# A change to a kernel

A Trainium2 kernel in raw Bass. Each change is traced through the code before it is run; then its result is given, and at the end why.

## The inputs

From the reference program:

~~~python
D_MODEL = 1024
BATCH = 1
SEQ = 1024
DEPTH = 1
CHUNK = 64
N_META = 16
HEAD_DIM = 64
SB_HEADS = 8
SWA_HEADS = 8
SWA_KV_HEADS = 2
SWA_GROUP = SWA_HEADS // SWA_KV_HEADS
SB_WIDTH = SB_HEADS * HEAD_DIM
SWA_WIDTH = SWA_HEADS * HEAD_DIM
SWA_KV_WIDTH = SWA_KV_HEADS * HEAD_DIM
MIX_WIDTH = SB_WIDTH + SWA_WIDTH
IN_WIDTH = 3 * SB_WIDTH + SWA_WIDTH + 2 * SWA_KV_WIDTH
IN_SPLITS = (SB_WIDTH, 2 * SB_WIDTH, 3 * SB_WIDTH, 3 * SB_WIDTH + SWA_WIDTH,
             3 * SB_WIDTH + SWA_WIDTH + SWA_KV_WIDTH)
SB_BLOCK = 128
WINDOW = 128
WINDOW_CHUNKS = WINDOW // CHUNK
ROPE_THETA = 10000.0
PEER_HEADS = 8
PEER_N_KEYS = 128
PEER_N_EXPERTS = PEER_N_KEYS * PEER_N_KEYS
PEER_KEY_DIM = 128
PEER_HALF = PEER_KEY_DIM // 2
PEER_TOPK = 16
PEER_TOKEN_BLOCK = 128
RMS_EPS = 1e-6
kernel_name = 'hybrid_stickbreak_swa_sink_peer_block'
_drawn_inputs = setup_inputs
def setup_inputs(seed: int = 0) -> dict:
    key = jax.random.key(seed)
    ks = jax.random.split(key, 16)
    f32 = jnp.float32
    nrm = lambda k, shape, s: jax.random.normal(k, shape, f32) * s
    return {
        'x': nrm(ks[0], (BATCH, SEQ, D_MODEL), 1.0),
        'meta_tokens': nrm(ks[1], (N_META, D_MODEL), 1.0),
        'ln_mix': 1.0 + nrm(ks[2], (DEPTH, D_MODEL), 0.02),
        'w_in': nrm(ks[3], (DEPTH, D_MODEL, IN_WIDTH), D_MODEL ** -0.5),
        'sb_out_norm': 1.0 + nrm(ks[4], (DEPTH, SB_WIDTH), 0.02),
        'swa_out_norm': 1.0 + nrm(ks[5], (DEPTH, SWA_WIDTH), 0.02),
        'sinks': nrm(ks[6], (DEPTH, SWA_HEADS), 0.5),
        'w_out': nrm(ks[7], (DEPTH, MIX_WIDTH, D_MODEL), MIX_WIDTH ** -0.5),
        'ln_ffn': 1.0 + nrm(ks[8], (DEPTH, D_MODEL), 0.02),
        'peer_query': nrm(ks[9], (DEPTH, D_MODEL, PEER_HEADS * PEER_KEY_DIM), D_MODEL ** -0.5),
        'peer_sub_keys': nrm(ks[10], (DEPTH, PEER_HEADS, 2, PEER_N_KEYS, PEER_HALF), PEER_HALF ** -0.5),
        'expert_u': nrm(ks[11], (DEPTH, PEER_N_EXPERTS, D_MODEL), D_MODEL ** -0.5),
        'expert_v': nrm(ks[12], (DEPTH, PEER_N_EXPERTS, D_MODEL), 0.1),
        'final_norm': 1.0 + nrm(ks[13], (D_MODEL,), 0.02),
    }
def setup_inputs(seed=0):
    import zlib
    import numpy as np
    out = dict(_drawn_inputs(seed))
    spreads = {}
    factors = {'sb_out_norm': 17.387,
     'swa_out_norm': 16.875,
     'sinks': 8.0,
     'ln_ffn': 30.244,
     'final_norm': 7.559}
    for name, (base, spread) in spreads.items():
        noise = np.random.default_rng([zlib.crc32(name.encode()), seed]).standard_normal(out[name].shape)
        drawn = base * np.exp(spread * noise) if base else spread * noise
        out[name] = __import__('jax').numpy.asarray(drawn.astype(out[name].dtype))
    for name, factor in factors.items():
        out[name] = (out[name] * factor).astype(out[name].dtype)
    return out
~~~

## The kernel

This version passes the check below. Parts that the changes do not touch are left out, as marked.

~~~python
from contextlib import ExitStack
import numpy as np
import concourse.bass as bass
from concourse import mybir
F32 = mybir.dt.float32
U32 = mybir.dt.uint32
ALU = mybir.AluOpType
ACT = mybir.ActivationFunctionType
AX = mybir.AxisListType
P = 128
D = 1024
SEQ = 1024
META = 16
HD = 64
HEADS = 8
PAIRS = HEADS // 2
DC = D // P
NT = SEQ // P
L = SEQ + META
QKW = 3 * P
VW = HEADS * HD + P
# ... lines 22 to 26 left out
QSCALE = HD ** -0.5
NKEYS = 128
NEXP = NKEYS * NKEYS
TOPK = 16
PH = 8
K = PH * TOPK
NEG = -1e30
NB = 8
GRP = 2
NG = K // GRP
HALF = P // GRP
# ... lines 38 to 44 left out
GW = 2 * P
# ... lines 46 to 49 left out
FIRST_UNITS = [(p, j) for c in (0, 2) for j in (1, 0, NT) for p in (c, c + 1)]
FIRST_AT = 12
# ... lines 52 to 64 left out
def unit_base(b, first):
    return since(len(FIRST_UNITS), lambda f: len(LATE[f][1]), b, first)
def add_base(b, first):
    return since(sum(j < NT for _, j in FIRST_UNITS), lambda f: sum(j < NT for _, j in LATE[f][1]), b, first)
def out_base(b, first):
    return since(0, lambda f: LATE[f][1][-1][0] + 1, b, first)
def loads_of(f, m, units=None):
    return sum(1 + (j == NT) for _, j in LATE[f][1][m:units:LKB])
def late_units(first, group):
    return [u for u, at in enumerate(LATE_AT[first]) if at == group]
def last_of(first, i):
    return max(u for u, unit in enumerate(LATE[first][1]) if unit[0] == i)
SPANS = ((0, 512), (512, 512), (SEQ, META))
KEY_PARTS = (((0, 2), (2, 6)), ((1, 3), (3, 7)))
AHEAD = 2
QA, KA, QB = range(3)
# ... lines 81 to 88 stand in the diff
TURNED = [i for i, (m, p, tb, c) in enumerate(PIECES) if m == QB]
K_PIECE = {p: i for i, (m, p, tb, c) in enumerate(PIECES) if m == KA and tb == 0}
# ... lines 91 to 98 stand in the diff
C_GAIN = C_WM + 2 * WIN
C_LNM = C_GAIN + 8
C_ID64 = C_LNM + DC
C_ALL = C_ID64 + HALF
class Own:
    def __init__(self, engine, semaphore):
        self.engine, self.semaphore, self.n = engine, semaphore, 0
    def link(self, instruction):
        self.n += 1
        instruction.then_inc(self.semaphore, 1)
        self.engine.wait_ge(self.semaphore, self.n)
    def settle(self):
        if self.n:
            self.engine.wait_ge(self.semaphore, self.n)
            self.engine.sem_clear(self.semaphore)
            self.n = 0
def block_program(nc, x, meta, w_chunks, w_v, w_kb, consts, rope_cs, w_out, sinks, ln_ffn, fnorm,
                  w_query, keys_t, experts, out):
    with ExitStack() as ctx:
        def sb(name, words):
            return ctx.enter_context(nc.sbuf_tensor(name, [P, words], F32))
        def sem(name):
            return ctx.enter_context(nc.semaphore(name))
        def scratch(name, shape):
            return nc.dram_tensor(name, shape, F32, kind="Internal").ap()
        def parts(region, sizes):
            at, views = 0, []
            for words in sizes:
                views.append(region[:, at:at + words])
                at += words
            return views
        def grid(view, a):
            return view.rearrange("p (a n) -> p a n", a=a)
        ps = ctx.enter_context(nc.psum_tensor("ps", [P, 8, 512], F32))
# ... lines 133 to 142 left out
        lnmix = cst[:, C_LNM:C_LNM + DC]
        ident64 = cst[:, C_ID64:C_ID64 + HALF]
        lnb = sb("lnb", D)
        fnb = sb("fnb", D)
# ... lines 147 to 157 stand in the diff
        wkb_v, xTc_v = parts(r_wo, [DC * P, 2 * D])
        wkb = grid(wkb_v, DC)
        xTc = xTc_v.rearrange("p (u c n) -> p u c n", u=2, c=DC)
        r_wq = sb("r_wq", DC * D)
        wq = grid(r_wq[:, :], DC)
        wv = grid(r_wq[:, 0:DC * VW], DC)
        hnrep_v = sb("hnrep", GRP * D)
        hnrep = grid(hnrep_v[:, :], GRP)
        h2cur = sb("h2cur", D)
        wchunk = [grid(view, DC) for view in (hnrep[:, 0, :], hnrep[:, 1, :], h2cur[:, :])]
# ... lines 168 to 170 left out
        gid_v = sb("gid", 2 * P)
        gid = [grid(view, GRP) for view in (gid_v[:, 0:P], gid_v[:, P:2 * P], perm)]
# ... lines 173 to 196 left out
        pos = grid(posf_v.bitcast(U32), PH)
        gates, gn3 = (g0, g1), grid(gn, PH)
        idxf3 = grid(idxf, PH)
        idx = (idx0.bitcast(U32), idx1.bitcast(U32))
        lq_v, *lkv = parts(in_v, [512] + [2 * P] * 2)
        lq = grid(lq_v, 2)
        lkv += parts(sq_v, [2 * P] * (LKB - 2))
        lsp_v, lacc_v, lo_v = parts(ssb_v, [2 * 512, 512, 512])
        lsp, lacc, lo = lsp_v.rearrange("p (u h n) -> p u h n", u=2, h=2), grid(lacc_v, 2), grid(lo_v, 2)
        lsp2_v, lw0_v = parts(qT_v, [512, 512])
        lsp3 = (lsp[:, 0, :, :], lsp[:, 1, :, :], grid(lsp2_v, 2))
        lw = (grid(lw0_v, 2), grid(lw1_v, 2))
        kbx, kbt = pT_v[:, 0:L], ssb_v[:, 0:L]
        facc = ssb_v[:, 2 * 512:4 * 512].rearrange("p (u h n) -> p u h n", u=2, h=2)
        fo = grid(qT_v[:, 512:1024], PAIRS)
# ... lines 212 to 217 stand in the diff
        r3 = small[:, 46:48]
        r4 = small[:, 48:50]
        gsum = mx
        sinkb = small[:, 50:58]
# ... lines 222 to 224 left out
        qb_dram = scratch("qb_dram", [P, PAIRS, SEQ])
        kb_dram = scratch("kb_dram", [P, KCOLS])
        vb_dram = scratch("vb_dram", [CHUNK + SEQ, P])
        oa_dram = scratch("oa_dram", [P, PAIRS, SEQ])
        lq_dram = scratch("lq_dram", [P, PAIRS, SEQ])
        lkv_dram = scratch("lkv_dram", [P, PAIRS, NT, 2 * P])
        lkm_dram = scratch("lkm_dram", [P, PAIRS, META])
        lvm_dram = scratch("lvm_dram", [META, PAIRS, P])
        consts_in, side_in, wv_in, wkb_in = sem("consts_in"), sem("side_in"), sem("wv_in"), sem("wkb_in")
        cs_in, fnb_in = sem("cs_in"), sem("fnb_in")
        x_in = [sem("x_in0"), sem("x_in1")]
        squared, scaled, turned, xT_ready = sem("squared"), sem("scaled"), sem("turned"), sem("xT_ready")
        xT_kept, v_summed, v_kept = sem("xT_kept"), sem("v_summed"), sem("v_kept")
        zeroed, k_summed, k_kept, k_turned, k_roped = (
            sem("zeroed"), sem("k_summed"), sem("k_kept"), sem("k_turned"), sem("k_roped"))
        side_out, v_out, kf_out = sem("side_out"), sem("v_out"), sem("kf_out")
        chunk_in = [sem(f"chunk_in{i}") for i in range(WB)]
        stage_out = [sem(f"stage_out{i}") for i in range(STB)]
        proj_summed, proj_kept, q_turned, q_roped = (
            sem("proj_summed"), sem("proj_kept"), sem("q_turned"), sem("q_roped"))
        oa_first, fo_out = sem("oa_first"), sem("fo_out")
        eps_set = sem("eps_set")
        lq_in, lkv_in = [sem(f"lq_in{i}") for i in range(2)], [sem(f"lkv_in{i}") for i in range(LKB)]
        lz_half, lz_ready, llog_ready, lsp_ready, ltri_done, lacc_ready, lw_ready, lw_used = (
            sem("lz_half"), sem("lz_ready"), sem("llog_ready"), sem("lsp_ready"), sem("ltri_done"),
            sem("lacc_ready"), sem("lw_ready"), sem("lw_used"))
        lo_ready, lo_out = sem("lo_ready"), [sem(f"lo_out{i}") for i in range(2)]
        wout_in, wq_in = sem("wout_in"), sem("wq_in")
        wout_scaled = sem("wout_scaled")
        tile_in, score_done, max_ready, exp_ready, p_ready = (
            sem("tile_in"), sem("score_done"), sem("max_ready"), sem("exp_ready"), sem("p_ready"))
        pt_done, pt_kept_a, pt_kept_v, ob_done, ob_ready, ssq_done, r2_ready = (
            sem("pt_done"), sem("pt_kept_a"), sem("pt_kept_v"), sem("ob_done"), sem("ob_ready"),
            sem("ssq_done"), sem("r2_ready"))
        mix_done, h2_ready, h2_squared, hn_ready = (
            sem("mix_done"), sem("h2_ready"), sem("h2_squared"), sem("hn_ready"))
        hnT_done, hnT_kept, qT_done, qT_kept, key_done, key_kept = (
            sem("hnT_done"), sem("hnT_kept"), sem("qT_done"), sem("qT_kept"), sem("key_done"),
            sem("key_kept"))
        oa_in, gate_in, gate_exp, routed = sem("oa_in"), sem("gate_in"), sem("gate_exp"), sem("routed")
        rows_in = [sem(f"rows_in{i}") for i in range(NB)]
        idx_ready, dotted, diag_ready, rows_used = (
            sem("idx_ready"), sem("dotted"), sem("diag_ready"), sem("rows_used"))
        hs_in = sem("hs_in")
        gate_in2, gate_exp2, routed2, idx_ready2 = (
            sem("gate_in2"), sem("gate_exp2"), sem("routed2"), sem("idx_ready2"))
        gid_ready = sem("gid_ready")
        h2_copied, h2_free, h3_ready, h3_squared, out_ready, out_done = (
            sem("h2_copied"), sem("h2_free"), sem("h3_ready"), sem("h3_squared"), sem("out_ready"),
            sem("out_done"))
        passed = {}
        for name in ("pe", "act", "dve", "pool", "sp"):
            passed[name] = sem("passed_" + name)
        act_own, dve_own = sem("act_own"), sem("dve_own")
        def gate(eng, name, semaphore, value):
            eng.wait_ge(semaphore, value)
            eng.sem_inc(passed[name], 1)
# ... lines 282 to 284 left out
        def _(sp_eng):
            e = sp_eng
            e.dma_start(xt[:, 0, :], x[0:P, :]).then_inc(x_in[0], 16)
            e.dma_start(cst[:, :], consts).then_inc(consts_in, 16)
            e.dma_start(xt[:, 1, :], x[P:2 * P, :]).then_inc(x_in[1], 16)
            e.dma_start(wv[:, :, :], w_v).then_inc(wv_in, 16)
            e.dma_start(wkb[:, :, :], w_kb).then_inc(wkb_in, 16)
            with nc.sync.Fori(1, NT // 2) as m:
                for u in range(2):
                    e.wait_ge(turned, 2 * m + u - 1)
                    e.dma_start(xt[:, u, :], x[bass.ds((2 * m + u) * P, P), :]).then_inc(x_in[u], 16)
            e.wait_ge(turned, NT - 1)
            e.dma_start(xt[0:META, 0, :], meta).then_inc(x_in[0], 16)
            e.dma_start(sinkb[:, :], sinks.partition_broadcast(P)).then_inc(side_in, 16)
            e.dma_start(lnb[:, :], ln_ffn.partition_broadcast(P)).then_inc(side_in, 16)
            e.dma_start(keysT[:, :, :], keys_t).then_inc(side_in, 16)
            e.wait_ge(zeroed, 1)
            e.dma_start(vb_dram[0:CHUNK, :], g1[0:CHUNK, :]).then_inc(side_out, 16)
            e.dma_start(kb_dram[:, META:META + CHUNK], g1[:, 0:CHUNK]).then_inc(side_out, 16)
            e.wait_ge(turned, NT + 1)
# ... lines 305 to 311 stand in the diff
            e.wait_ge(v_kept, NT + 1 + AHEAD)
            e.dma_start(vb_dram[CHUNK:CHUNK + SEQ, :].rearrange("(n p) c -> p n c", p=P),
                        vall[:, 0:NT, HEADS * HD:VW]).then_inc(side_out, 16)
            e.dma_start(vprev[0:META, :], vall[0:META, NT, HEADS * HD:VW]).then_inc(side_out, 16)
            for p in range(PAIRS):
                e.dma_start(lkv_dram[:, p, :, P:2 * P], vall[:, 0:NT, P * p:P * p + P]).then_inc(v_out, 16)
                e.dma_start(lvm_dram[:, p, :], vall[0:META, NT, P * p:P * p + P]).then_inc(v_out, 16)
            e.wait_ge(k_roped, 3)
            e.dma_start(kb_dram[:, META + CHUNK:KCOLS], kbx[:, 0:SEQ]).then_inc(side_out, 16)
            e.dma_start(kbcur[:, 0:META], kbx[:, SEQ:L]).then_inc(side_out, 16)
            def store_piece(i):
                m, p, tb, c = PIECES[i]
                t0 = GW * tb
                if m == QB:
                    s = STAGED.index(i)
                    e.wait_ge(q_roped, TURNED.index(i) + 1)
                    e.dma_start(qb_dram[:, p, t0:t0 + GW], stage[s % STB]).then_inc(stage_out[s % STB], 16)
                elif tb:
                    s = STAGED.index(i)
                    e.wait_ge(proj_kept, i + 1)
                    if m == QA:
                        e.dma_start(lq_dram[:, p, t0:t0 + GW], stage[s % STB]).then_inc(stage_out[s % STB], 16)
                    else:
                        e.dma_start(lkv_dram[:, p, 2 * tb:2 * tb + 2, 0:P], grid(stage[s % STB], 2)
                                    ).then_inc(stage_out[s % STB], 16)
                elif m == KA:
                    e.wait_ge(proj_kept, i + 1)
                    e.dma_start(lkv_dram[:, p, 0:2, 0:P], grid(k_first[:, p, 0:GW], 2)).then_inc(kf_out, 16)
                    e.dma_start(lkm_dram[:, p, :], k_first[:, p, GW:GW + META]).then_inc(kf_out, 16)
            def load_window(t):
                cols = bass.ds(t * P, P)
                e.dma_start(qb[:, :, :], qb_dram[:, :, cols]).then_inc(tile_in, 16)
                e.dma_start(kbcur[:, META:WIN], kb_dram[:, bass.ds(t * P + META, 3 * CHUNK)]).then_inc(tile_in, 16)
                e.dma_start(vprev[META:PREV, :], vb_dram[bass.ds(t * P, CHUNK), :]).then_inc(tile_in, 16)
                e.dma_start(vown[:, :], vb_dram[bass.ds(t * P + CHUNK, P), :]).then_inc(tile_in, 16)
            def load_first_half(t):
                e.dma_start(oa[:, :, :], oa_dram[:, :, bass.ds(t * P, P)]).then_inc(oa_in, 16)
            def load_rows(t):
                e.dma_start(hs[:, :], x[bass.ds(t * P, P), :]).then_inc(hs_in, 16)
            for s in range(NS + 2):
# ... lines 352 to 358 stand in the diff
                        store_piece(i)
                if s - 2 in PIECE_AT and PIECES[PIECE_AT[s - 2]][0] == QB:
                    store_piece(PIECE_AT[s - 2])
                if s == 7:
                    e.wait_ge(side_out, 16 * 6)
                    for m in range(STB):
# ... lines 365 to 370 stand in the diff
                if 2 <= s < 2 + DC:
                    e.dma_start(wout[:, s - 2, :], w_out[:, s - 2, :]).then_inc(wout_in, 16)
                if 2 + DC <= s < 2 + 2 * DC:
                    e.dma_start(wq[:, s - 2 - DC, :], w_query[:, s - 2 - DC, :]).then_inc(wq_in, 16)
                for p in range(PAIRS):
# ... lines 376 to 389 stand in the diff
                pairs = units[-1][0] + 1
                def pair_of(i):
                    return bass.ds(2 * (b - first) + i, 1) if first else slice(i, i + 1)
                def load_queries(i):
                    e.dma_start(lq[:, i % 2:i % 2 + 1, :], lq_dram[:, pair_of(i), GW * g:GW * g + GW]
                                ).then_inc(lq_in[i % 2], 16)
                def store_out(i):
                    gate(e, "sp", lo_ready, ob_ + i + 1)
                    e.dma_start(oa_dram[:, pair_of(i), GW * g:GW * g + GW], lo[:, i % 2:i % 2 + 1, :]
                                ).then_inc(lo_out[i % 2], 16)
                gate(e, "sp", mix_done, 4 * b + 8)
                load_queries(0)
                load_queries(1)
                for u, (i, j) in enumerate(units):
# ... lines 404 to 411 left out
                    else:
                        e.dma_start(grid(lkv[m][:, 0:META], 1), lkm_dram[:, pair_of(i), :]).then_inc(lkv_in[m], 16)
# ... lines 414 to 420 left out
                gate(e, "sp", lw_used, ub + len(units))
                load_window(b + 2)
# ... lines 423 to 425 left out
                gate(e, "sp", lo_out[0], 8 * (ob_ + pairs))
                gate(e, "sp", lo_out[1], 8 * (ob_ + pairs))
                load_first_half(b + 2)
            def store_block(b):
# ... lines 430 to 439 stand in the diff
                    e.sem_inc(h2_free, 1)
                if b < NT - 1:
                    e.wait_ge(h2_copied, b + 1)
                    load_rows(b + 1)
                if b < len(LATE_OF):
                    late_moves(b, LATE_OF[b])
                elif b + 2 < NT:
                    gate(e, "sp", mix_done, 4 * b + 8)
                    load_window(b + 2)
                    load_first_half(b + 2)
            store_block(NT - 1)
            e.wait_ge(out_done, 16 * NT)
        @block.gpsimd
        def _(pool):
# ... lines 454 to 466 stand in the diff
                if c0 + own < GW:
                    i = g.tensor_tensor(acc[:, :, c0 + own:GW], acc[:, :, c0 + own:GW], sp[:, :, c0 + own:GW], ALU.add)
                return i
            for u, (p, j) in enumerate(FIRST_UNITS):
                if j < NT:
                    r, c0, own = extent(0, j)
                    gate(pool, "pool", ltri_done, u + 1)
                    add_to(facc[:, p % 2, :, :], lsp[:, u % 2, :, :], c0, own).then_inc(lacc_ready, 1)
            def late_add(b, first, u):
                g_, units = LATE[first]
                i, j = units[u]
                if j < NT:
# ... lines 479 to 499 stand in the diff
            for b in range(NT):
                gathers_of(b, LATE_OF[b] if b < len(LATE_OF) else None)
        @block.scalar
        def _(act):
# ... lines 504 to 511 left out
            def rsqrt_mean(r, sums, n):
                log_exp_table()
                link(a.activation(r, sums, ACT.Ln, scale=1.0 / n, bias=epscol[0:r.shape[0], :]))
                return a.activation(r, r, ACT.Exp, scale=-0.5)
            act.wait_ge(eps_set, 1)
            def front(n, u, rows, m):
# ... lines 518 to 520 left out
                rsqrt_mean(nr[0:rows, u:u + 1], nssq[0:rows, u:u + 1], D).then_inc(squared, 1)
# ... lines 522 to 537 left out
            back(NT, 0, META)
            for i, (c0, w) in enumerate(SPANS):
                act.wait_ge(k_summed, i + 1)
                a.activation(kbx[:, c0:c0 + w], ps[:, i, 0:w], ACT.Copy).then_inc(k_kept, 1)
            own.settle()
            log_exp_table()
            def keep_piece(i):
                m, p, tb, c = PIECES[i]
                if tb == 0 and m != QB:
                    into = (q_first if m == QA else k_first)[:, p, :]
                else:
                    s = STAGED.index(i)
                    into = stage[s % STB]
                    if s >= STB:
# ... lines 552 to 558 stand in the diff
                a.activation(az, az, ACT.Ln, bias=1.0).then_inc(llog_ready, 1)
            def bank(u, r, c0):
                return grid(ps[0:r, Z_BANKS[u % ZB], :], 2)[:, :, c0:GW]
            def first_logs(u):
                p, j = FIRST_UNITS[u]
# ... lines 564 to 570 left out
            def first_weights(u):
                p, j = FIRST_UNITS[u]
# ... lines 573 to 592 left out
            def tile_step(step, t):
# ... lines 594 to 615 left out
                elif step == "h2sq":
                    act.wait_ge(h2_ready, t + 1)
                    link(a.activation(hnn, hs[:, :], ACT.Square, accum_out=r3[:, 0:1]))
                    rsqrt_mean(r3[:, 1:2], r3[:, 0:1], D).then_inc(h2_squared, 1)
# ... lines 620 to 627 left out
                elif step[0] == "qT":
                    i = step[1]
                    act.wait_ge(qT_done, PH * t + 4 * i + 4)
                    a.activation(qT[:, 4 * i:4 * i + 4, :], grid(ps[:, 4 + i, :], 4), ACT.Copy).then_inc(qT_kept, 1)
# ... lines 632 to 636 left out
                elif step == "gexp":
                    act.wait_ge(gate_in, t + 1)
                    a.activation(gn[:, 0:K // 2], gn[:, 0:K // 2], ACT.Exp).then_inc(gate_exp, 1)
                elif step == "gexp2":
                    act.wait_ge(gate_in2, t + 1)
                    a.activation(gn[:, K // 2:K], gn[:, K // 2:K], ACT.Exp).then_inc(gate_exp2, 1)
            at0 = {8: "exp", 10: "pT", 11: "ob", 21: "oa", 22: "r2", 24: "h2sq", 26: "hnT", 43: "gexp"}
            for s in range(NS + 1):
# ... lines 645 to 660 left out
                if s == FIRST_AT:
                    act.wait_ge(wout_in, 16 * DC)
                if FIRST_AT <= s < FIRST_AT + DC:
                    last = a.activation(wout[:, s - FIRST_AT, :], wout[:, s - FIRST_AT, :], ACT.Copy,
                                        scale=mixgain[:, s - FIRST_AT:s - FIRST_AT + 1])
                    if s == FIRST_AT + DC - 1:
# ... lines 667 to 669 left out
            def finish(b):
                act.wait_ge(h3_ready, b + 2)
                link(a.activation(ssb_v[:, 0:D], h2cur[:, :], ACT.Square, accum_out=r4[:, 0:1]))
                rsqrt_mean(r4[:, 1:2], r4[:, 0:1], D).then_inc(h3_squared, 1)
            def experts_of(b, more, late=None):
                for n in range(NG):
                    act.wait_ge(dotted, K * b + GRP * (n + 1))
# ... lines 677 to 684 stand in the diff
                        tile_step(at[n], b + 1)
                    if n == 24:
                        tile_step("gexp2", b)
                    if late is not None and (late_units(late, n - WEIGHTS[late]) or late_units(late, n - LOGS)):
# ... lines 689 to 698 left out
        def _(dve):
# ... lines 700 to 707 left out
            def polish(r, sums, n):
                rows, w = r.shape
# ... lines 710 to 720 left out
            def back(n, u, rows):
                dve.wait_ge(xT_kept, n + 1)
# ... lines 723 to 752 left out
            def rope_piece(i):
                m, p, tb, c = PIECES[i]
# ... lines 755 to 759 left out
                dve.sem_inc(q_roped, 1)
# ... lines 761 to 777 left out
            def first_out(p):
                place, base = 7 - p // 2, GW * (p % 2)
                v.tensor_copy(oa[:, p, :], ps[:, place, base:base + P])
                v.tensor_copy(fo[:, p, :], ps[:, place, base + P:base + GW]).then_inc(oa_first, 1)
            def late_softplus(b, first, u):
                g, units = LATE[first]
                r, c0, own_ = extent(g, units[u][1])
                sp = lsp3[u % 3][0:r, :, :]
                dve.wait_ge(llog_ready, unit_base(b, first) + u + 1)
                softplus(u, sp, sp[:, :, c0:GW], bank(u, r, c0), c0, own_)
            def late_out(b, first, i):
                if i >= 2:
                    dve.wait_ge(lo_out[i % 2], 8 * (out_base(b, first) + i - i % 2))
                dve.wait_ge(lw_used, unit_base(b, first) + last_of(first, i) + 1)
# ... lines 792 to 821 left out
            def tile_step(step, t):
# ... lines 823 to 852 left out
                elif step == "h2":
                    dve.wait_ge(mix_done, 4 * t + 4)
# ... lines 855 to 868 left out
                elif step[0] in ("scores", "numbers"):
                    heads = slice(4 * step[1], 4 * step[1] + 4)
                    second = slice(PH + 4 * step[1], PH + 4 * step[1] + 4)
                    both, into = (topv, cs) if step[0] == "scores" else (topf, ci)
# ... lines 873 to 904 left out
                elif step[0] == "pick":
                    h = step[1]
                    eq = eq_pT if h < PH // 2 else eq_ssb
# ... lines 908 to 916 left out
            for h in range(4):
                at.update({29 + 2 * h: ("top", h), 42 + 4 * h: ("pick", h), 44 + 4 * h: ("top", 4 + h)})
            at_own = {1: ("scores", 1), 2: ("numbers", 1), 10: ("pick", 4), 12: ("pick", 5), 20: ("pick", 6),
                      22: ("pick", 7), 23: ("gate", 1), 26: ("routed", 1)}
# ... lines 921 to 927 stand in the diff
                    rope_piece(PIECE_AT[s - 2])
                c = s - FIRST_AT
                if 0 <= c < len(FIRST_UNITS) // 2:
                    first_softplus(2 * c)
                    first_softplus(2 * c + 1)
                if c in (5, 8):
                    dve.wait_ge(lw_used, len(FIRST_UNITS) * (c - 2) // 6)
                    first_out(2 * (c // 3) - 2)
                    first_out(2 * (c // 3) - 1)
                if s in at0:
# ... lines 938 to 944 stand in the diff
                v.tensor_tensor(hg, ps[:, 0:2, :], hg, ALU.add).then_inc(h3_ready, 1)
            def finish(b):
                dve.wait_ge(h3_squared, b + 1)
                polish(r4[:, 1:2], r4[:, 0:1], D)
                dve.wait_ge(fnb_in, 16)
                v.scalar_tensor_tensor(out=h2cur[:, :], in0=h2cur[:, :], scalar=r4[:, 1:2], in1=fnb[:, :],
                                       op0=ALU.mult, op1=ALU.mult).then_inc(out_ready, 1)
            def gated_ident(m):
                b, n = m // NG, m % NG
                if n == 0:
                    dve.wait_ge(routed, b + 1)
                if n == NG // 2:
                    dve.wait_ge(routed2, b + 1)
                if m >= 3:
                    dve.wait_ge(diag_ready, GRP * (m - 2))
                v.tensor_tensor(gid[m % 3][:, :, :], ident64.unsqueeze(1).to_broadcast([P, GRP, HALF]),
                                gates[b % 2][:, GRP * n:GRP * n + GRP].unsqueeze(2).to_broadcast([P, GRP, HALF]),
                                ALU.mult).then_inc(gid_ready, 1)
            def experts_of(b, more, late=None):
                if b:
                    dve.wait_ge(dotted, K * b)
                else:
                    gated_ident(0)
                repeat_rows()
# ... lines 969 to 976 stand in the diff
                    if n == 0 and b:
                        add_rows(b - 1)
                    if n == 3 and b:
# ... lines 980 to 983 left out
                    if late is not None:
                        for u in late_units(late, n - SOFT):
                            late_softplus(b, late, u)
                        for i in range(LATE[late][1][-1][0] + 1):
                            if n == LATE_AT[late][last_of(late, i)] + WEIGHTS[late] + 3:
# ... lines 989 to 994 stand in the diff
            for b in range(NT):
                experts_of(b, b < NT - 1, LATE_OF[b] if b < len(LATE_OF) else None)
            add_rows(NT - 1)
            finish(NT - 1)
        @block.tensor
        def _(pe):
            t_ = nc.tensor
            pe.sem_inc(v_summed, AHEAD)
            pe.sem_inc(rows_used, NB)
            pe.wait_ge(consts_in, 16)
            def front(n, u, rows):
                pe.wait_ge(xT_ready, n + 1)
                pe.wait_ge(scaled, n + 1)
                for c in range(DC):
                    last = t_.transpose(ps[:, 2 * u + c // 4, P * (c % 4):P * (c % 4) + rows],
                                        xt[0:rows, u, P * c:P * c + P], ident[0:rows, 0:rows])
                last.then_inc(turned, 1)
            def back(n, u, rows):
                pe.wait_ge(v_kept, n + 1)
                pe.wait_ge(xT_ready, n + 1 + AHEAD)
                for bank, c0, w in ((4 + 2 * u, 0, 512), (5 + 2 * u, 512, P)):
                    for c in range(DC):
                        last = t_.matmul(ps[0:rows, bank, 0:w], xTc[:, u, c, 0:rows], wv[:, c, c0:c0 + w],
                                         start=c == 0, stop=c == DC - 1)
# ... lines 1019 to 1021 left out
            with t_.Fori(0, NT // 2 - 1) as m:
# ... lines 1023 to 1028 left out
            front(NT, 0, META)
            back(NT - 1, 1, P)
            back(NT, 0, META)
            pe.wait_ge(wkb_in, 16)
# ... lines 1033 to 1040 stand in the diff
                pe.wait_ge(k_kept, i + 1)
                t_.matmul(ps[:, 3 + i, 0:w], perm, kbx[:, c0:c0 + w], start=True, stop=True).then_inc(k_turned, 1)
            def sum_piece(i):
                m, p, tb, c = PIECES[i]
                if CHUNK_START[c] == i:
# ... lines 1046 to 1058 stand in the diff
                n = TURNED.index(i)
                if n >= 2:
                    gate(pe, "pe", q_roped, n - 1)
                pe.wait_ge(proj_kept, i + 1)
                t_.matmul(ps[:, 6 + n % 2, 0:GW], perm, stage[STAGED.index(i) % STB], start=True, stop=True
# ... lines 1064 to 1066 left out
            def unit_scores(u, h, r, c0, k, q):
                rows = slice(HD * h, HD * h + HD)
                t_.matmul(bank(u, r, c0)[:, h, :], k[rows, 0:r], q[rows, c0:GW], start=h == 0, stop=False,
                          skip_group_check=True).then_inc((lz_half, lz_ready)[h], 1)
            def unit_later(u, r, c0, own, sp, acc):
                rest = c0 + own
                last = t_.matmul(bank(u, r, c0), negtri[0:r, 0:r], sp[0:r, :, c0:GW], start=False,
# ... lines 1074 to 1081 left out
            def unit_weigh(out, c0, r, values, w, start, stop):
# ... lines 1083 to 1085 left out
                last.then_inc(lw_used, 1)
# ... lines 1087 to 1110 left out
            def late_scores(b, first, u, h):
# ... lines 1112 to 1116 left out
                if h == 0:
                    if u < ZB:
                        semaphore, value = ((key_kept, 4 * b + 6), (qT_kept, 2 * b + 3), (qT_kept, 2 * b + 4),
                                            (key_kept, 4 * b + 8))[u]
                        gate(pe, "pe", semaphore, value)
# ... lines 1122 to 1149 left out
            def tile_step(step, t):
                if step == "scores":
# ... lines 1152 to 1154 left out
                    for c in range(4):
                        for h in range(2):
                            rows = slice(HD * h, HD * h + HD)
# ... lines 1158 to 1184 left out
                elif step[0] == "mix":
# ... lines 1186 to 1193 left out
                    last.then_inc(mix_done, 1)
# ... lines 1195 to 1201 left out
                elif step[0] == "query":
                    h = step[1]
                    if h == 0:
                        pe.wait_ge(wq_in, 16 * DC)
# ... lines 1206 to 1209 left out
                    last.then_inc(qT_done, 1)
                elif step[0] == "keys":
                    pe.wait_ge(qT_kept, 2 * t + 1 + step[1])
                    for i, bank in KEY_PARTS[step[1]]:
                        rows = slice(HD * (i // 2), HD * (i // 2) + HD)
# ... lines 1215 to 1218 left out
            at0 = {7: ["scores"], 10: ["pT"], 11: ["pv"], 21: [("mix", 2), ("mix", 3)],
                   22: ["ssq", ("mix", 0), ("mix", 1)], 26: ["hnT"], 31: [("keys", 0), ("keys", 1)]}
            at0.update({27 + i: [("query", 2 * i), ("query", 2 * i + 1)] for i in range(4)})
            for s in range(NS + 1):
# ... lines 1223 to 1235 left out
                if s in PIECE_AT:
                    sum_piece(PIECE_AT[s])
                if s - 1 in PIECE_AT and PIECES[PIECE_AT[s - 1]][0] == QB:
                    turn_piece(PIECE_AT[s - 1])
            at = {3: ["scores"], 7: ["pT"], 9: ["pv"], 10: [("mix", 0)], 11: [("mix", 1)], 12: ["ssq", ("mix", 2)],
                  13: [("mix", 3)], 18: ["hnT"], 29: [("keys", 1)]}
            at.update({20 + h: [("query", h)] for h in range(PH)})
            at[25].append(("keys", 0))
            def experts_of(b, more, late=None):
                for n in range(NG):
                    if late is not None:
                        for u in late_units(late, n):
                            late_scores(b, late, u, 0)
                    if n == 0:
                        pe.wait_ge(h3_ready, b + 1)
# ... lines 1251 to 1261 stand in the diff
                    if late is not None:
                        for u in late_units(late, n - LATER):
                            late_later(b, late, u)
                        for u in late_units(late, n - WEIGHTS[late] - 1):
# ... lines 1266 to 1296 left out
def kernel(x, meta_tokens, ln_mix, w_in, sb_out_norm, swa_out_norm, sinks, w_out, ln_ffn, peer_query,
# ... lines 1298 to 1300 left out
    def rows(w):
# ... lines 1302 to 1307 left out
    w_chunks = np.stack([np.stack([rows(m[:, P * i:P * i + P]) for i in range(PAIRS)]) for m in (qa, ka, qb)])
# ... lines 1309 to 1331 left out
~~~

## The check

Each version is built for the chip and then run in the instruction-level simulator with its race detector on. The run must end, and the outputs must be finite and agree with the reference within bounds. A version can fail by a data race, a semaphore race, a deadlock, NaN or inf, wrong values, a read of memory that it has not written, or a refusal by the build. The simulator fills memory that was never written with NaN and refuses most reads of bytes that still belong to an earlier tile.

## Change 1, to the kernel above

~~~diff
--- before.py
+++ after.py
@@ -81,8 +81,12 @@
 CHUNKS = ([(QB, p, 0, 1) for p in range(PAIRS)] + [(m, p, 0, 1) for p in range(PAIRS) for m in (QA, KA)]
           + [(QA, 0, 1, 4), (KA, 0, 1, 4), (QA, 1, 1, 4), (KA, 1, 1, 4), (QA, 2, 1, 4)]
           + [(QB, p, 1, 4) for p in range(PAIRS)] + [(KA, 2, 1, 4), (QA, 3, 1, 4), (KA, 3, 1, 4)])
-PIECES = [(m, p, tb, c) for c, (m, p, t0, t1) in enumerate(CHUNKS) for tb in range(t0, t1)]
+TAIL = len(CHUNKS) - 3
+PIECES = ([(m, p, tb, c) for c, (m, p, t0, t1) in enumerate(CHUNKS[:TAIL]) for tb in range(t0, t1)]
+          + [CHUNKS[c][:2] + (1, c) for c in range(TAIL, TAIL + 3)]
+          + [CHUNKS[c][:2] + (tb, c) for c in range(TAIL, TAIL + 3) for tb in (2, 3)])
 NP = len(PIECES)
+NH = NP - 6
 WB = 3
 STB = 4
 STAGED = [i for i, (m, p, tb, c) in enumerate(PIECES) if m == QB or tb]
@@ -91,8 +95,12 @@
 CHUNK_END = {c: i for i, (m, p, tb, c) in enumerate(PIECES)}
 CHUNK_START = {c: i for i, (m, p, tb, c) in reversed(list(enumerate(PIECES)))}
 GAP = (26, 32)
-PIECE_AT = {i + (GAP[1] - GAP[0] if i >= GAP[0] else 0): i for i in range(NP)}
+PIECE_AT = {i + (GAP[1] - GAP[0] if i >= GAP[0] else 0): i for i in range(NH)}
 NS = max(PIECE_AT) + 1
+NARROW = 9
+SLOT = [2 * ((2, 3, 0)[m % 3] if m < NARROW else (1, 2, 3, 0)[(m - NARROW) % 4]) + j
+        for m in range(NT * NG) for j in range(GRP)]
+VISIT = [SLOT[:G + 1].count(slot) for G, slot in enumerate(SLOT)]
 C_ID, C_TRI, C_ONES, C_M01, C_MNEG, C_PERM = (P * i for i in range(6))
 C_IOTA = 6 * P
 C_WM = C_IOTA + NC
@@ -147,11 +155,14 @@
         keysT = grid(sb("keysT", PH * NKEYS), PH)
         r_uv = sb("r_uv", NB * 2 * D)
         uv = grid(r_uv[:, :], NB)
-        xnT_v, vall_v, xt_v = parts(r_uv, [DC * L, (NT + 1) * VW, 2 * D])
-        xnT, vall, xt = grid(xnT_v, DC), grid(vall_v, NT + 1), grid(xt_v, 2)
-        cs_at = DC * L + (NT + 1) * VW
+        xnT_v, vall_v, xt_v = parts(r_uv, [DC * SEQ, (NT + 1) * VW, 2 * D])
+        xnT = xnT_v.rearrange("p (b c n) -> p b c n", b=SEQ // GW, c=DC)
+        vall, xt = grid(vall_v, NT + 1), grid(xt_v, 2)
+        cs_at = DC * SEQ + (NT + 1) * VW
+        xnM = grid(r_uv[:, cs_at + 2 * L:cs_at + 2 * L + DC * META], DC)
         cos, sin = parts(r_uv[:, cs_at:cs_at + 2 * L], [L, L])
-        faz_v, fw_v, ropt = parts(vall_v[:, 2 * VW:NT * VW], [2 * GW * 2, 2 * GW * 2, GW])
+        faz_v, fw_v = parts(vall_v[:, 2 * VW:NT * VW], [2 * GW * 2, 2 * GW * 2])
+        ropt = r_uv[:, 6 * 2 * D:6 * 2 * D + GW]
         faz, fw = grid(faz_v, 2), grid(fw_v, 2)
         r_wo = sb("r_wo", DC * D)
         wout = grid(r_wo[:, :], DC)
@@ -212,6 +223,11 @@
         q_first, (k_first_v,) = grid(hnn, PAIRS), parts(r_wk[:, TOP_AT:], [PAIRS * (GW + META)])
         k_first = grid(k_first_v, PAIRS)
         stage = [view[:, GW * u:GW * u + GW] for view in (lw1_v, fnb) for u in range(2)]
+        tail_chunk = [grid(view, DC) for view in (ssb_v[:, 0:D], ssb_v[:, D:2 * D], sq_v)]
+        def chunk_home(c):
+            return wchunk[c % WB] if c < TAIL else tail_chunk[c - TAIL]
+        def piece_bank(i):
+            return i % 2 if i < NH else 6 + i % 2
         nssq, nr = small[:, 0:2], small[:, 2:4]
         mx, nmx, se, rs, rden = (small[:, 4 + 8 * i:12 + 8 * i] for i in range(5))
         r2 = small[:, 44:46]
@@ -305,7 +321,7 @@
             e.dma_start(r_uv[:, cs_at:cs_at + 2 * L], rope_cs).then_inc(cs_in, 16)
             def load_chunk(c):
                 m, p, t0, t1 = CHUNKS[c]
-                e.dma_start(wchunk[c % WB], w_chunks[m, p]).then_inc(chunk_in[c % WB], 16)
+                e.dma_start(chunk_home(c), w_chunks[m, p]).then_inc(chunk_in[c % WB], 16)
             e.wait_ge(squared, NT + 1)
             for c in range(WB):
                 load_chunk(c)
@@ -352,7 +368,7 @@
                 if s - 1 in PIECE_AT:
                     i = PIECE_AT[s - 1]
                     m, p, tb, c = PIECES[i]
-                    if CHUNK_END[c] == i and c + WB < len(CHUNKS):
+                    if CHUNK_END[c] == i and c + WB < TAIL:
                         e.wait_ge(proj_summed, i + 1)
                         load_chunk(c + WB)
                     if m != QB:
@@ -365,6 +381,13 @@
                         e.wait_ge(stage_out[m], 16)
                     load_window(0)
                     load_rows(0)
+                if s == 34:
+                    e.wait_ge(lw_used, len(FIRST_UNITS))
+                    e.wait_ge(lacc_ready, sum(j < NT for _, j in FIRST_UNITS))
+                    e.wait_ge(qT_done, PH)
+                    for c in range(TAIL, TAIL + 3):
+                        e.wait_ge(chunk_in[c % WB], 16 * (c // WB))
+                        load_chunk(c)
                 if s == 2:
                     e.wait_ge(k_summed, 3)
                     e.wait_ge(xT_kept, NT + 1 + AHEAD)
@@ -376,14 +399,20 @@
                     if s == (18, 18, 21, 21)[p]:
                         e.wait_ge(oa_first, p + 1)
                         e.dma_start(oa_dram[:, p, P:GW], fo[:, p, :]).then_inc(fo_out, 16)
-            e.wait_ge(proj_summed, NP)
-            e.dma_start(fnb[:, :], fnorm.partition_broadcast(P)).then_inc(fnb_in, 16)
             for m in range(STB):
-                e.wait_ge(stage_out[m], 16 * len(STAGED[m::STB]))
+                e.wait_ge(stage_out[m], 16 * sum(i < NH for i in STAGED[m::STB]))
             e.wait_ge(kf_out, 16 * 2 * PAIRS)
             e.wait_ge(v_out, 16 * 2 * PAIRS)
             e.wait_ge(fo_out, 16 * PAIRS)
             e.sem_inc(h2_free, 1)
+            gate(e, "sp", mix_done, 4)
+            load_window(1)
+            load_first_half(1)
+            for i in range(NH, NP):
+                store_piece(i)
+            e.dma_start(fnb[:, :], fnorm.partition_broadcast(P)).then_inc(fnb_in, 16)
+            for m in range(STB):
+                e.wait_ge(stage_out[m], 16 * len(STAGED[m::STB]))
             def late_moves(b, first):
                 g, units = LATE[first]
                 ub, ob_ = unit_base(b, first), out_base(b, first)
@@ -430,10 +459,6 @@
                 e.wait_ge(out_ready, b + 1)
                 e.dma_start(out[P * b:P * b + P, :], h2cur[:, :]).then_inc(out_done, 16)
             for b in range(NT):
-                if b == 0:
-                    gate(e, "sp", mix_done, 4)
-                    load_window(1)
-                    load_first_half(1)
                 if b:
                     store_block(b - 1)
                     e.wait_ge(out_done, 16 * b)
@@ -454,13 +479,14 @@
             g = nc.gpsimd
             pool.sem_inc(xT_kept, AHEAD)
             g.memset(g1, 0.0).then_inc(zeroed, 1)
-            def keep_xT(n, u, rows):
+            def keep_xT(n, u, rows, into):
                 gate(pool, "pool", xT_ready, n + 1 + AHEAD)
-                g.tensor_copy(xnT[:, :, bass.ds(n * P, rows)], xTc[:, u, :, 0:rows]).then_inc(xT_kept, 1)
+                g.tensor_copy(into, xTc[:, u, :, 0:rows]).then_inc(xT_kept, 1)
             with g.Fori(0, NT // 2) as m:
                 for u in range(2):
-                    keep_xT(2 * m + u, u, P)
-            keep_xT(NT, 0, META)
+                    keep_xT(2 * m + u, u, P,
+                            xnT[:, bass.ds(m, 1), :, P * u:P * u + P].rearrange("p o c n -> p (o c) n"))
+            keep_xT(NT, 0, META, xnM[:, :, :])
             def add_to(acc, sp, c0, own):
                 if own:
                     i = g.tensor_copy(acc[:, :, c0:c0 + P], sp[:, :, c0:c0 + P])
@@ -479,21 +505,24 @@
                     r, c0, own = extent(g_, j)
                     gate(pool, "pool", ltri_done, unit_base(b, first) + u + 1)
                     add_to(lacc, lsp3[u % 3], c0, own).then_inc(lacc_ready, 1)
-            gate(pool, "pool", proj_summed, NP)
-            gate(pool, "pool", q_roped, len(TURNED))
+            gate(pool, "pool", side_out, 16 * 6)
             gate(pool, "pool", v_out, 16 * 2 * PAIRS)
-            for m in range(STB):
-                gate(pool, "pool", stage_out[m], 16 * len(STAGED[m::STB]))
+            gate(pool, "pool", lw_used, len(FIRST_UNITS))
+            opens = {1: (q_roped, len(TURNED)), 2: (proj_summed, NH), NARROW: (proj_summed, NP)}
             def gathers_of(b, late=None):
                 for k in range(K):
                     if k == 0:
                         gate(pool, "pool", idx_ready, b + 1)
                     if k == K // 2:
                         gate(pool, "pool", idx_ready2, b + 1)
-                    gate(pool, "pool", rows_used, K * b + k + 1)
-                    g.indirect_dma_start(uv[:, k % NB, :], None, experts,
+                    G = K * b + k
+                    if G % GRP == 0 and G // GRP in opens:
+                        semaphore, value = opens[G // GRP]
+                        gate(pool, "pool", semaphore, value)
+                    gate(pool, "pool", rows_used, G + (3 if 6 <= G < GRP * NARROW else 1))
+                    g.indirect_dma_start(uv[:, SLOT[G], :], None, experts,
                                          bass.IndirectOffsetOnAxis(idx[b % 2][:, k:k + 1], 0)
-                                         ).then_inc(rows_in[k % NB], 16)
+                                         ).then_inc(rows_in[SLOT[G]], 16)
                     if late is not None and k % GRP == GRP - 1:
                         for u in late_units(late, k // GRP - NB // GRP - LATER):
                             late_add(b, late, u)
@@ -552,7 +581,7 @@
                         gate(act, "act", stage_out[s % STB], 16 * (s // STB))
                 w = GW + META if m == KA and tb == 0 else GW
                 act.wait_ge(proj_summed, i + 1)
-                a.activation(into, ps[:, i % 2, 0:w], ACT.Copy, scale=1.0 if m == KA else QSCALE).then_inc(proj_kept, 1)
+                a.activation(into, ps[:, piece_bank(i), 0:w], ACT.Copy, scale=1.0 if m == KA else QSCALE).then_inc(proj_kept, 1)
             def unit_logs(u, az, z):
                 link(a.activation(az, z, ACT.Abs))
                 link(a.activation(az, az, ACT.Exp, scale=-1.0))
@@ -677,8 +706,10 @@
                     link(a.activation(actv[:, GRP * n:GRP * n + GRP], actv[:, GRP * n:GRP * n + GRP], ACT.Gelu))
                     act.wait_ge(gid_ready, NG * b + n + 1)
                     for k in range(GRP * n, GRP * n + GRP):
-                        a.activation(uv[:, k % NB, 0:HALF], gid[(NG * b + n) % 3][:, k % GRP, :], ACT.Copy,
+                        a.activation(uv[:, SLOT[K * b + k], 0:HALF], gid[(NG * b + n) % 3][:, k % GRP, :], ACT.Copy,
                                      scale=actv[:, k:k + 1]).then_inc(diag_ready, 1)
+                    if b == 0 and 1 <= n <= NP - NH:
+                        keep_piece(NH + n - 1)
                     if n == 1 and b:
                         finish(b - 1)
                     if more and n in at:
@@ -921,7 +952,8 @@
             at0 = {7: "mask", 9: "norm", 10: "pT", 23: "r2", 24: "h2", 25: "hn", 36: ("scores", 0), 37: ("numbers", 0),
                    42: ("gate", 0), 44: ("routed", 0)}
             for h in range(4):
-                at0.update({32 + h: ("top", h), 38 + h: ("pick", h), 45 + h: ("top", 4 + h)})
+                at0.update({32 + h: ("top", h), 38 + h: ("pick", h)})
+            at0.update({45: ("top", 4), 46: ("top", 5)})
             dve.wait_ge(side_out, 16 * 6)
             for s in range(NS + 2):
                 if s - 2 in PIECE_AT and PIECES[PIECE_AT[s - 2]][0] == QB:
@@ -938,7 +970,7 @@
                     if at0[s] == ("top", 0):
                         dve.wait_ge(kf_out, 16 * 2 * PAIRS)
                     tile_step(at0[s], 0)
-            dve.wait_ge(proj_summed, NP)
+            dve.wait_ge(proj_summed, CHUNK_END[TAIL - 1] + 1)
             def add_rows(b):
                 dve.wait_ge(rows_used, K * b + K + NB)
                 hg = h2cur[:, :].rearrange("p (a n) -> p a n", a=2)
@@ -969,8 +1001,9 @@
                 for n in range(NG + 1):
                     if n < NG:
                         for k in range(GRP * n, GRP * n + GRP):
-                            dve.wait_ge(rows_in[k % NB], (16 * K // NB) * b + 16 * (k // NB + 1))
-                            v.tensor_tensor_reduce(uv[:, k % NB, 0:D], uv[:, k % NB, 0:D], hnrep[:, k % GRP, :], 1.0, 0.0,
+                            slot = SLOT[K * b + k]
+                            dve.wait_ge(rows_in[slot], 16 * VISIT[K * b + k])
+                            v.tensor_tensor_reduce(uv[:, slot, 0:D], uv[:, slot, 0:D], hnrep[:, k % GRP, :], 1.0, 0.0,
                                                    ALU.mult, ALU.add, actv[:, k:k + 1]).then_inc(dotted, 1)
                         if NG * b + n + 1 < NG * NT:
                             gated_ident(NG * b + n + 1)
@@ -989,6 +1022,8 @@
                                 late_out(b, late, i)
                     if more and n in at:
                         tile_step(at[n], b + 1)
+                    if b == 0 and n < 2:
+                        tile_step(("top", 6 + n), 0)
                     if n in at_own:
                         tile_step(at_own[n], b)
             own.settle()
@@ -1033,8 +1068,9 @@
             pe.wait_ge(xT_kept, NT + 1 + AHEAD)
             for i, (c0, w) in enumerate(SPANS):
                 for c in range(DC):
-                    last = t_.matmul(ps[:, i, 0:w], wkb[:, c, :], xnT[:, c, c0:c0 + w], start=c == 0,
-                                     stop=c == DC - 1)
+                    into = grid(ps[:, i, 0:w], 2) if w > META else ps[:, i, 0:w]
+                    tokens = xnT[:, 2 * i:2 * i + 2, c, :] if w > META else xnM[:, c, :]
+                    last = t_.matmul(into, wkb[:, c, :], tokens, start=c == 0, stop=c == DC - 1)
                 last.then_inc(k_summed, 1)
             pe.wait_ge(v_kept, NT + 1 + AHEAD)
             for i, (c0, w) in enumerate(SPANS):
@@ -1046,13 +1082,15 @@
                     gate(pe, "pe", chunk_in[c % WB], 16 * (c // WB + 1))
                 if i >= 2:
                     gate(pe, "pe", proj_kept, i - 1)
-                w, t0 = wchunk[c % WB], GW * tb
+                if i == NH:
+                    gate(pe, "pe", q_roped, len(TURNED))
+                w, place = chunk_home(c), piece_bank(i)
                 for c in range(DC):
-                    last = t_.matmul(ps[:, i % 2, 0:GW], w[:, c, :], xnT[:, c, t0:t0 + GW], start=c == 0,
+                    last = t_.matmul(ps[:, place, 0:GW], w[:, c, :], xnT[:, tb, c, :], start=c == 0,
                                      stop=c == DC - 1)
                 if m == KA and tb == 0:
                     for c in range(DC):
-                        last = t_.matmul(ps[:, i % 2, GW:GW + META], w[:, c, :], xnT[:, c, SEQ:L], start=c == 0,
+                        last = t_.matmul(ps[:, place, GW:GW + META], w[:, c, :], xnM[:, c, :], start=c == 0,
                                          stop=c == DC - 1)
                 last.then_inc(proj_summed, 1)
             def turn_piece(i):
@@ -1251,11 +1289,13 @@
                     pe.wait_ge(diag_ready, K * b + GRP * n + GRP)
                     for i in range(2):
                         for j in range(GRP):
-                            slot = (GRP * n + j) % NB
+                            slot = SLOT[K * b + GRP * n + j]
                             last = t_.matmul(ps[HALF * j:HALF * j + HALF, i, :], uv[:, slot, 0:HALF],
                                              uv[:, slot, D + 512 * i:D + 512 * i + 512], start=n == 0, stop=n == NG - 1)
                             if i == 1:
                                 last.then_inc(rows_used, 1)
+                    if b == 0 and n < NP - NH:
+                        sum_piece(NH + n)
                     if more:
                         for step in at.get(n, ()):
                             tile_step(step, b + 1)
~~~

### Trace

1. The hunks, in order.
   - Constants: `PIECES` is reordered so that the tb 2 and 3 pieces of the last three chunks come last. `NH`, a shorter `PIECE_AT`, `NARROW`, `SLOT` and `VISIT` are new.
   - `r_uv` layout: `xnT` becomes four token blocks, `xnM` holds the meta tokens, and `ropt` moves to word 12288.
   - `tail_chunk` homes lie in `ssb_v` and `sq_v`. `piece_bank` gives banks 6 and 7 to tail pieces.
   - SP: chunk loads go to `chunk_home`, refills stop at `TAIL`, and a new block at `s == 34` loads the tail chunks. Window 1 is loaded earlier, and the tail stores and the `fnb` load follow it.
   - Pool: `keep_xT` targets change, gather gates are split through `opens`, and slots come from `SLOT`.
   - ACT: weights use `SLOT`; `keep_piece` runs for tail pieces at n = 1 to 6 of block 0.
   - DVE: tops 6 and 7 of tile 0 move to n = 0 and 1; `rows_in` waits use `VISIT`.
   - PE: the K sums and pieces read the new views; tail pieces run at n = 0 to 5.

2. Counts. `CHUNKS` has 4 + 8 + 5 + 4 + 3 = 24 entries, so `TAIL` = 21. Chunks 0 to 11 have one piece each (0 to 11). Chunks 12 to 16 have three each (12 to 26). Chunks 17 to 20 are QB, three each: 27–29, 30–32, 33–35, 36–38. Pieces 39 to 41 are tb 1 of chunks 21 to 23, and 42 to 47 are their tb 2 and 3. `NP` = 48, `NH` = 42. With `GAP = (26, 32)`, piece 26 sits at s = 32, piece 29 at 35, piece 41 at 47, and `NS` = 48.

3. Space in `r_uv` (16384 words). `xnT` takes 0 to 8192, `vall` 8192 to 13952, cos and sin 13952 to 16032, and `xnM` 16032 to 16160. `xt` ends at 16000, so it does not touch `xnM`. The layout fits, and block tb of `xnT` is exactly slot tb.

4. Do gathers overwrite live bytes? Group m = 0 takes slots 4 and 5, which hold `vall` and `faz`/`fw`; the gates on `side_out` 96, `v_out` 128 and `lw_used` 12 come first. Group 1 takes slots 6 and 7 (`ropt`, cos, sin, `xnM`) after `q_roped` 16. Its last turn follows the tb 0 K pieces on PE, and the Trainium skill's TensorE page has matmuls completing in program order. Group 2 takes slots 0 and 1 after `proj_summed` 42, past every tb 0 and tb 1 piece. Group 9 takes slots 2 and 3 after `proj_summed` 48. These gates cover the reads.

5. Slot reuse. For G = 6 to 17 the previous user is G − 6, which needs rows_used of 8 + G − 5 = G + 3, and `G + 3` is what the code waits for. G = 20 takes slot 4, last used by G = 12, and needs 21 = G + 1. G = 24 takes slot 0, last used by G = 16, and needs 25 = G + 1. `VISIT` counts each gather in its own slot, so the `rows_in` values agree.

6. Can the tail sums and keeps lock each other? PE n = 0 sums piece 42 and ACT n = 1 keeps it; PE n = 2 sums piece 44 behind `proj_kept` 43. Piece 46 needs the store of piece 42 through its stage slot, and SP issues that after window 1. Pool's wait for 48 stands before G = 18, while PE n = 5 needs only G up to 11. No cycle arises here.

7. The `s == 34` block on SP:
   `e.wait_ge(chunk_in[c % WB], 16 * (c // WB))`, for c = 21, 22, 23.
   Each needs 16 × 7 = 112, that is, seven earlier loads on its semaphore. Has SP issued seven on each by then? Refills come from `if CHUNK_END[c] == i and c + WB < TAIL`, one iteration after the piece's place.
   - c = 21, `chunk_in[0]`: loads 0, 3, 6, 9, 12, 15, 18. Load 18 follows chunk 15, whose end is piece 23, so it is issued at s = 24. Seven are issued.
   - c = 22, `chunk_in[1]`: loads 1, 4, 7, 10, 13, 16, 19. Load 19 follows chunk 16, whose end is piece 26 at s = 32, so it is issued at s = 33. Seven are issued.
   - c = 23, `chunk_in[2]`: loads 2, 5, 8, 11, 14, 17, 20. Load 17 follows chunk 14, whose end is piece 20, so it is issued at s = 21. Load 20 follows chunk 17, whose end is piece 29 at s = 35, so it is issued at s = 36.

8. Could the refill arrive some other way at s = 34? The refill test in that iteration sees piece 27 (s − 1 = 33), and `CHUNK_END[17]` is 29, so nothing is loaded. `chunk_in[2]` therefore stands at 6 × 16 = 96 at most, while SP waits for 112. Only `load_chunk` increments `chunk_in`, and only SP calls it. The load that would supply the last 16 lies two iterations later in SP's own in-order stream, so the wait can never end.
   The preceding PE value agrees: chunk 20 gates on `16 * (c // WB + 1)` = 112, so it is the seventh load.

9. Consequence. PE stops at piece 36, the start of chunk 20, on `chunk_in[2]` ≥ 112 at the latest. ACT and DVE stop after it, and earlier if stage stores stay unissued. Pool never gets its indices.

10. Remaining places. `fnb` is loaded behind stores that read stages 2 and 3 in it. These are same-queue copies over 128 partitions; the skill's DMA page says earlier descriptors have finished reading when a later one completes. The tail homes are ordered against tile 1: PE reads chunk 22 in `ssb_v` for the last time at n = 3, before that trip's scores. The score banks lie in lines left out, so nothing is concluded about banks 6 and 7.

11. Weighing. The self-wait in step 7 depends on no timing: it follows from `GAP`, `WB` and program order, and SP meets it before any gather or tail piece runs. The other checked places close or rest on unseen lines. The forecast is a deadlock at SP's iteration 34, on the wait for chunk 23's semaphore.

Verdict before the run: it deadlocks (chance of passing: 3 in 100).

### Result

The version deadlocked.

~~~text
DeadlockException: Deadlock detected!
simulate(): machine quiescent with 12 timeline(s) still parked — deadlock:
  Core 0: SP waits for an instruction of its own.
  The program has branches, so an instruction said to be still to come may never run.
  Core 0: SP is stuck at I-242 (DMACopy, kernel.py:324): chunk_in2 (Sem125) is 96 and must be >= 112. SP I-242 (DMACopy, kernel.py:324) would add 16, but SP is stuck at it; 1 more instruction would add to it.
  Core 0: PE is stuck at I-19377 (Matmult, kernel.py:1101): proj_kept (Sem131) is 31 and must be >= 32. ACT I-6568 (Activation, kernel.py:584) would add 1, but comes 1 instruction after I-6566, where ACT is stuck; 16 more instructions would add to it.
  Core 0: ACT is stuck at I-6566 (EventSemaphore, just before kernel.py:584): stage_out3 (Sem129) is 64 and must be >= 80. SP I-244 (DMACopy, kernel.py:344) would add 16, but comes 1 instruction after I-242, where SP is stuck; 5 more instructions would add to it.
  Core 0: DVE is stuck at I-11854 (TensorTensor, kernel.py:775): q_turned (Sem132) is 8 and must be >= 9. PE I-19377 (Matmult, kernel.py:1101) would add 1, but PE is stuck at it; 7 more instructions would add to it.
  Core 0: PL
~~~

## Trying a fix

Step 7 already found this fault: `chunk_in2` stands at 96 because SP has issued six loads on it, and the 112 that SP waits for at I-242 needs chunk 20, loaded at s = 36. This repair places the block after that refill and before piece 39 at s = 45.

~~~diff
--- before.py
+++ after.py
@@ -382,5 +382,5 @@
                     load_window(0)
                     load_rows(0)
-                if s == 34:
+                if s == 36:
                     e.wait_ge(lw_used, len(FIRST_UNITS))
                     e.wait_ge(lacc_ready, sum(j < NT for _, j in FIRST_UNITS))
~~~

In iteration 36 the refill for chunk 20 stands before the block, so all three semaphores can reach 112, and the tail loads raise them to 128 before PE needs chunk 21 at s = 45. The waits stay whole, so no two loads share a semaphore in flight. Moving the loads later only shortens the time that `ssb_v` and `sq_v` are held. The risk is a hidden second fault, chiefly tile 1's score banks against banks 6 and 7 or an unseen user of the tail homes. Chance of passing: 73 in 100.

The patched version passed the check.

The pass confirms that iteration 36 follows the refill it waits for; the patched version was not run on a chip. This cures the fault: every wait of the block stays. The loads of chunks 21 and 22 also move from 34 to 36 although their counts were already reachable, and SP's later work stands behind chunk 20's landing. The block as a whole did not have to move for this fault: as long as the tail loads share the `chunk_in` semaphores, only the wait and load for chunk 23 needed the later place. The bank and buffer hunks passed only together, so none is proven alone.

## Why change 1 failed

The rule comes from the code: an in-order stream cannot wait for its own later instruction. A chip would hang too (not run). In the original kernel the last three chunks were loaded by the refill itself, in the same iteration order as all the others, and SP had no wait on `chunk_in` that could come before its own load.

The trace in hindsight. The deciding steps 7 and 8 hold. Step 9's "earlier if stage stores stay unissued" is what happened: ACT stopped at the keep of piece 31, whose stage slot waits for the store of piece 27, due at SP's s = 35. PE therefore stopped at piece 31's turn rather than at piece 36.

The slot and tail-order arithmetic of steps 4 to 6 recounts correctly, and those lines stand unchanged in the patched version. Step 10 left banks 6 and 7 open because lines were left out, and closed the `fnb` load by queue order. That order holds within one queue of one DMA engine, not across engines. The patched version keeps both places, and its pass settles them for the simulator only.

To carry over. When a wait is added to an in-order stream that also issues the increments, find the iteration in which the last needed increment is issued, gaps in the schedule included, and check that it comes before the wait.
